# A change to a kernel

A Trainium2 kernel in Tile. Each change is traced through the code before it is run; then its result is given, and at the end why.

## The inputs

From the reference program:

~~~python
D_MODEL = 1024
BATCH = 1
SEQ = 2048
DEPTH = 1
CTX_LEN = 256
GRID_W = 64
D_MIX = 2 * D_MODEL
W_BR = D_MIX // 4
NORM_EPS = 1e-6
HY_ORDER = 2
HY_EMB = 33
HY_BANDS = (HY_EMB - 1) // 2
HY_HID = 64
HY_SHORT = 3
HY_TARGET = 1e-2
HY_MIN_DECAY = math.log(HY_TARGET) / 1.5
HY_MAX_DECAY = math.log(HY_TARGET) / 0.3
HY_EPS = 1e-6
RG_HEADS = 8
RG_HD = W_BR // RG_HEADS
RG_C = 8.0
RG_CONV = 4
HG_DK = 128
HG_HEADS = W_BR // HG_DK
HG_CHUNK = 64
M2_HD = 64
M2_HEADS = W_BR // M2_HD
M2_GROUPS = 2
M2_STATE = 128
M2_CONV = 4
M2_CHUNK = 64
M2_XBC = W_BR + 2 * M2_GROUPS * M2_STATE
PIECES = (3 * W_BR, W_BR, W_BR, W_BR, W_BR, W_BR, W_BR, W_BR, W_BR, M2_XBC, M2_HEADS, W_BR)
IN_COLS = sum(PIECES)
SPLIT_IDX = tuple(int(v) for v in np.cumsum(PIECES)[:-1])
kernel_name = 'hybrid_hyena_rglru_hgrn2_ssd_prefix'
_first_inputs = setup_inputs
_narrow_inputs = setup_inputs
~~~

The reference program's inputs, by name, type and shape:

~~~text
x: float32 [1, 2048, 1024]
c: float32 [1, 1024]
ctx: float32 [1, 256, 1024]
c_ctx: float32 [1024]
w_mod: float32 [1, 1024, 3072]
b_mod: float32 [1, 3072]
norm_w: float32 [1, 1024]
w_in: float32 [1, 1024, 7176]
w_out: float32 [1, 2048, 1024]
hy_conv_w: float32 [1, 3, 1536]
hy_conv_b: float32 [1, 1536]
hy_w1: float32 [1, 33, 64]
hy_b1: float32 [1, 64]
hy_w2: float32 [1, 64, 64]
hy_b2: float32 [1, 64]
hy_w3: float32 [1, 64, 2048]
hy_freq: float32 [1, 64]
hy_skip: float32 [1, 2, 512]
rg_conv_w: float32 [1, 2, 4, 512]
rg_conv_b: float32 [1, 2, 512]
rg_wa: float32 [1, 2, 8, 64, 64]
rg_ba: float32 [1, 2, 512]
rg_wx: float32 [1, 2, 8, 64, 64]
rg_bx: float32 [1, 2, 512]
rg_lam: float32 [1, 2, 512]
hg_lb: float32 [1, 2, 512]
hg_norm_w: float32 [1, 512]
m2_conv_w: float32 [1, 2, 4, 1024]
m2_conv_b: float32 [1, 2, 1024]
m2_dt_bias: float32 [1, 2, 8]
m2_a_log: float32 [1, 2, 8]
m2_d: float32 [1, 2, 8]
m2_norm_w: float32 [1, 512]
final_norm_w: float32 [1024]
~~~

## The kernel

This version passes the check below. Parts that the changes do not touch are left out, as marked.

~~~python
import math
from contextlib import ExitStack
from itertools import chain
import numpy as np
import concourse.bass as bass
import concourse.tile as tile
from concourse import mybir
from concourse._compat import with_exitstack
F32 = mybir.dt.float32
F32R = mybir.dt.float32r
I32 = mybir.dt.int32
BF16 = mybir.dt.bfloat16
AF = mybir.ActivationFunctionType
ALU = mybir.AluOpType
AX = mybir.AxisListType
PSUM = bass.MemoryType.PSUM
DRAM = bass.MemoryType.DRAM
D = 1024
KD = D // 128
NL = 2048
NC = 256
NT = NC + NL
W = 512
CH = 128
EPS = 1e-6
C_HY, C_GHY, C_RG, C_GRG, C_Q, C_FF, C_FB, C_V, C_GHG, C_XBC, C_DT, C_GM2 = (
    0, 1536, 2048, 2560, 3072, 3584, 4096, 4608, 5120, 5632, 6656, 6664)
def _layout():
    rows = {}
    n = 0
    for name, r in (
        ("c", 8), ("c_ctx", 8), ("b_mod", 24), ("norm_w", 8),
        ("hy_conv_w", 36), ("hy_conv_b", 12),
        ("rg_conv_w", 32), ("rg_conv_b", 8), ("rg_ba", 8), ("rg_bx", 8), ("rg_lam", 8),
        ("m2_conv_w", 64), ("m2_conv_b", 16), ("hg_lb", 8), ("hy_skip", 8),
    ):
        rows[name] = (n, r)
        n += r
    return rows, n
PROWS, NPROWS = _layout()
NPT = (NPROWS + 127) // 128
def host_constants():
    f = np.float32
    n = NL
    t = np.linspace(0.0, 1.0, n, dtype=f)[:, None]
    bands = np.linspace(1e-4, 15, 16, dtype=f)[None]
    ang = f(2.0 * math.pi / n) * np.arange(n, dtype=f)[:, None] * bands
    emb = np.concatenate([t, np.cos(ang), -np.sin(ang)], axis=-1).T
    zt = np.zeros((2, 64, n // 2))
    zt[:, :33] = emb.reshape(33, 2, n // 2).transpose(1, 0, 2)
    lo, hi = math.log(1e-2) / 1.5, math.log(1e-2) / 0.3
    deltas = np.abs(np.linspace(lo, hi, W, dtype=f))
    win = np.exp(-t * deltas).T
    win = np.concatenate([win, np.zeros((W, 1))], axis=1)
    n2 = np.arange(128)[:, None, None]
    k1 = np.arange(17)[None, :, None]
    k2 = np.arange(128)[None, None, :]
    ph = 2.0 * math.pi * ((n2 * (k1 + 32 * k2)) % 4096) / 4096.0
    ec, es = np.cos(ph), np.sin(ph)
    ef = np.stack([ec, es, -es], axis=2)
    eg = np.stack([ec, es - ec, -es - ec], axis=2)
    for k in (0, 16):
        eg[:, k] = np.stack([0.0 * ec[:, k], ec[:, k], -es[:, k]], axis=1)
    wk = np.where((np.arange(17) == 0) | (np.arange(17) == 16), 1.0, 2.0)[None, :, None] / 4096.0
    ict, ist = np.transpose(ec, (2, 1, 0)) * wk, np.transpose(es, (2, 1, 0)) * wk
    ei = np.stack([ict, ist, -ist], axis=2)
    d1 = np.zeros((8, 16, 32, 8))
    dk = np.zeros((4, 32, 32, 4))
    d2 = np.zeros((32, 4, 4, 16))
    n1 = np.arange(16)
    for j in range(32):
# ... lines 72 to 83 left out
    gt = (s[:, None] > s[None, :])
    lvl = np.zeros((2, 4, 32, 6, 32))
    u = np.arange(32)
    lvl[:, :, :, 0, :] = np.eye(32)
# ... lines 88 to 94 left out
    return {
        "k_zt": g(zt.reshape(128, n // 2)), "k_win": g(win),
        "k_ef": g(ef), "k_eg": g(eg), "k_ei": g(ei),
        "k_d1": g(d1.reshape(128, 256)), "k_d2": g(d2.reshape(128, 64)),
        "k_dk": g(dk.reshape(128, 128)),
        "k_tri": g(np.stack([ident, le, gt, le.T, gt.T], axis=1)),
        "k_t64": g(np.stack([le & near, gt & near, le.T & near, gt.T & near], axis=1)),
        "k_lvl": g(lvl.reshape(2, 128, 6 * 32).transpose(1, 0, 2)),
    }
def weave(*streams, stop=False):
    live = [[g, 0.0, total] for g, total in streams]
    while live:
        s = min(live, key=lambda t: t[1] / t[2])
        cost = next(s[0], None)
        if cost is not None:
            s[1] += max(cost, 1e-3)
            continue
        if stop and s[0] is streams[0][0]:
            return
        live.remove(s)
# ... lines 115 to 128 left out
def pipelined(streams):
    live = []
    for s in chain(streams, [None] * 8):
        live = ([s] if s is not None else []) + live
        kept = []
        for g in live:
            c = next(g, None)
            if c is not None:
                kept.append(g)
                yield c
        live = kept
def run(*streams):
    for g in streams:
        for _ in g:
            pass
class Kern:
    def __init__(self, ctx, tc, a):
        self.ctx, self.tc, self.nc, self.a = ctx, tc, tc.nc, a
        self.const = self.pool(ctx, "const")
        self.mid = None
        self.dr = ctx.enter_context(tc.tile_pool(name="dr", bufs=1, space=DRAM))
        self.pmap, self.turn, self.ready = {}, {}, {}
        self.silu = True
        self.evac = self.nc.scalar.copy
    def pool(self, e, name, bufs=1, side="left"):
        return e.enter_context(self.tc.tile_pool(name=name, bufs=bufs, side=side, reuse_waits="tile"))
    def banks(self, e, name, side, tags, more=False, **names):
        p = e.enter_context(self.tc.tile_pool(name=name, bufs=1, space=PSUM, side=side, reuse_waits="tile"))
        for n, t in chain(((t, t) for t in tags), names.items()):
            old = self.pmap.get(n, [])
            self.pmap[n] = [(p, t, tags[t])] * tags[t] + (old if more else [])
            if more:
                e.callback(self.pmap.__setitem__, n, old)
    def pst(self, name):
        slots = self.pmap[name]
        self.turn[name] = i = self.turn.get(name, -1) + 1
        p, tag, n = slots[i % len(slots)]
        return p.tile([128, 512], F32, tag=tag, name=name, bufs=n)
    def dt(self, name, shape):
        return self.dr.tile(list(shape), F32, tag=name, name=name)
    def mm(self, out, lhsT, rhs, start, stop):
        self.nc.tensor.matmul(out=out, lhsT=lhsT, rhs=rhs, start=start, stop=stop)
    def mm3(self, out, l, r, first, last):
        (lh, ll), (rh, rl) = l, r
        self.mm(out, lh, rh, first, False)
        self.mm(out, lh, rl, False, False)
        self.mm(out, ll, rh, False, last)
    def tr(self, out, in_):
        self.nc.tensor.transpose(out=out, in_=in_, identity=self.ident)
    def params(self):
        nc, a, const = self.nc, self.a, self.const
        tri = const.tile([128, 5, 128], F32, name="tri")
        nc.sync.dma_start(out=tri, in_=a["k_tri"])
        self.ident = tri[:, 0, :]
        self.tri = tri
        lvl = self.mid.tile([128, 2, 6, 32], F32, name="lvl")
        nc.sync.dma_start(out=lvl, in_=a["k_lvl"].rearrange("p d (l t) -> p d l t", l=6))
        self.lvl = lvl
        ones = const.tile([128, 128], F32, name="ones")
        nc.vector.memset(ones, 1.0)
        self.ones = ones
        cols = const.tile([128, NPT * 128], F32, name="cols")
        with ExitStack() as e:
            p = self.pool(e, "prm")
            for i in range(NPT):
                r = min(128, NPROWS - i * 128)
                t = p.tile([128, 128], F32, name=f"prow{i}")
                nc.sync.dma_start(out=t[:r], in_=a["params"][i * 128:i * 128 + r])
                q = self.pst("prt")
                nc.tensor.transpose(out=q[:, :r], in_=t[:r], identity=self.ident[:r, :r])
                nc.scalar.copy(out=cols[:, i * 128:i * 128 + r], in_=q[:, :r])
        self.cols = cols
        self.epsb = const.tile([128, 1], F32, name="epsb")
        nc.vector.memset(self.epsb, EPS)
    def col(self, name, i=0, n=None):
        o, r = PROWS[name]
        return self.cols[:, o + i:o + i + (n or 1)]
    def bcast_rows(self, dst, src, n):
        for o in range(0, n, 512):
            m = min(512, n - o)
            q = self.pst("bc")
            self.mm(q[:, :m], self.ones[0:1, :], src[0:1, o:o + m], True, True)
            self.nc.scalar.copy(out=dst[:, o:o + m], in_=q[:, :m])
    def rstd(self, out, ss, inv_n, pool, w, tag):
        nc = self.nc
        v = pool.tile([128, w], F32, tag=f"{tag}v", name=f"{tag}v")
        r = pool.tile([128, w], F32, tag=f"{tag}r", name=f"{tag}r")
        t = pool.tile([128, w], F32, tag=f"{tag}t", name=f"{tag}t")
        nc.vector.tensor_scalar(out=v, in0=ss, scalar1=inv_n, scalar2=EPS, op0=ALU.mult, op1=ALU.add)
        nc.scalar.activation(out=r, in_=v, func=AF.Sqrt)
        nc.vector.reciprocal(out=r, in_=r)
        nc.vector.tensor_tensor(out=t, in0=r, in1=r, op=ALU.mult)
        nc.vector.tensor_tensor(out=t, in0=t, in1=v, op=ALU.mult)
        nc.vector.tensor_scalar(out=t, in0=t, scalar1=-0.5, scalar2=1.5, op0=ALU.mult, op1=ALU.add)
        nc.vector.tensor_tensor(out=out, in0=r, in1=t, op=ALU.mult)
    def modulation(self, p):
        nc, a, const = self.nc, self.a, self.const
        self.sc = const.tile([128, 8, 2], F32, name="sc")
        self.sh = const.tile([128, 8, 2], F32, name="sh")
        self.gb = const.tile([128, D], F32, name="gb")
        cond = p.tile([128, 8, 32], F32, name="cond")
        nc.vector.memset(cond, 0.0)
        o, _ = PROWS["c"]
        sg = p.tile([128, 16], F32, name="csg")
        nc.scalar.activation(out=sg, in_=self.cols[:, o:o + 16], func=AF.Silu)
        nc.vector.tensor_copy(out=cond[:, :, 0:2], in_=sg.rearrange("p (s k) -> p k s", s=2))
        brow = p.tile([1, D], F32, name="brow")
        nc.sync.dma_start(out=brow, in_=a["b_mod"][0:1, 2 * D:3 * D])
        cols = p.tile([128, 32], F32, name="mcol")
        self.sel = p.tile([128, 1], F32, name="msel")
        nc.vector.tensor_reduce(
            out=self.sel, in_=self.ident.rearrange("p (k s) -> p k s", s=32)[:, :, 0:1].rearrange("p k s -> p (k s)"),
            op=ALU.add, axis=AX.X)
        for j in range(24):
            wt = p.tile([128, 8, 128], F32, tag="wm", name="wm", bufs=4)
# ... lines 244 to 248 left out
            r = p.tile([128, 128], F32, tag="mrow", name="mrow", bufs=2)
            nc.scalar.copy(out=r, in_=q[:, :128])
            if j < 16:
                t = q[:, 128:256]
                self.tr(t, r)
                tv = t.rearrange("p (k s) -> p s k", s=32)[:, 0:2]
                nc.vector.tensor_reduce(out=cols[:, 2 * j:2 * j + 2], in_=tv, op=ALU.add, axis=AX.X)
            else:
                c = slice((j - 16) * 128, (j - 15) * 128)
# ... lines 258 to 270 left out
    def h_tiles(self, n, pool, name):
        return [pool.tile([128, 8, n], F32R, tag=f"{w}{n}", name=f"{w}{name}", bufs=1) for w in ("hi", "lo")]
    def load_h(self, h, src, t0, n, s, xp):
        nc = self.nc
        hi, lo = h
        for u in range(0, n, 256):
            xt = [xp.tile([128, D], F32, tag="x", name="x", bufs=4) for i in range(2)]
            ss = xp.tile([128, 4], F32, tag="ss", name="ss", bufs=2)
            rs = xp.tile([128, 2], F32, tag="rs", name="rs", bufs=2)
            for i in range(2):
                nc.sync.dma_start(out=xt[i], in_=src[t0 + u + i * 128:t0 + u + (i + 1) * 128, :])
                for c in range(2):
                    sq = xp.tile([128, 2, 256], F32, tag="h", name="sq", bufs=2)
# ... lines 284 to 291 left out
            for k in range(0, 8, 2):
                q = self.pst("xT")
                t = xp.tile([128, 2, 256], F32, tag="h", name="h", bufs=2)
# ... lines 295 to 303 left out
                eng.tensor_tensor(
                    out=lo[:, k:k + 2, u:u + 256], in0=t, in1=hi[:, k:k + 2, u:u + 256], op=ALU.subtract)
                yield 0.44
    def spill(self):
        d = self.dt
        self.HY = [d(f"HY{i}", [W, NL]) for i in range(3)]
        self.G1 = d("G1", [128, 4, NL])
        self.U2 = d("U2", [128, 4, NT])
        self.G3 = d("G3", [128, 4, NL])
        self.Q = d("Q", [128, 4, NT])
        self.Z = [d("ZF", [128, 4, NT]), d("ZB", [128, 4, NT])]
        self.V = d("V", [NT, W])
        self.G8 = d("G8", [NL, W])
        self.X9 = d("X9", [128, 8, NT])
        self.DT = d("DT", [NT, 8])
        self.G11 = d("G11", [NL, W])
    def weights(self, c0, n, wp):
        nc = self.nc
        if c0 in self.ready:
            return self.ready.pop(c0)
        raw = wp.tile([128, 8, 260], F32, tag="wraw", name="wraw", bufs=1)
        nc.sync.dma_start(
            out=raw[:, :, :n], in_=self.a["w_in"][0, :, c0:c0 + n].rearrange("(k p) c -> p k c", p=128))
        hi = wp.tile([128, 8, 260], F32R, tag="whi", name="whi")
        lo = wp.tile([128, 8, 260], F32R, tag="wlo", name="wlo")
        self.evac(out=hi[:, :, :n], in_=raw[:, :, :n])
        nc.gpsimd.tensor_tensor(out=lo[:, :, :n], in0=raw[:, :, :n], in1=hi[:, :, :n], op=ALU.subtract)
        return hi, lo
    def gate(self, out, q):
        nc = self.nc
        if self.silu:
            nc.scalar.activation(out=out, in_=q, func=AF.Silu)
            return
        nc.scalar.activation(out=out, in_=q, func=AF.Sigmoid)
        nc.vector.tensor_tensor(out=out, in0=out, in1=q, op=ALU.mult)
    def conv_cm(self, c0, j):
        nc = self.nc
        def emit(w, block):
            (hi, lo), u0, n = block
            wh, wl = w
            t0 = u0 - NC
            first, last = t0 == 0, t0 + n == NL
            for r in (j, j + 1):
                q = self.pst("pq")
# ... lines 348 to 352 left out
                u = self.yp.tile([128, n + 4], F32, tag="hu", name="hu")
# ... lines 354 to 363 left out
                y = self.yp.tile([128, n + 4], F32, tag="hv", name="hv")[:, a:b]
                cw = lambda t: self.hcw[:, t, r:r + 1]
                nc.scalar.activation(out=y, in_=u[:, a + 1:b + 1], func=AF.Identity, scale=cw(1), bias=cw(3))
                for t in (0, 2):
# ... lines 368 to 371 left out
                    z = self.yp.tile([128, n + 4], F32, tag="hz", name="hz")[:, a:b]
# ... lines 373 to 375 left out
                if r >= 8:
                    g = self.yp.tile([128, n + 4], F32, tag="hg", name="hg")[:, a:b]
# ... lines 378 to 382 left out
    def cm(self, c0, j, dst, ep, gate=False, ctx=True, base=0):
        nc = self.nc
        def emit(w, block):
            (hi, lo), u0, n = block
            wh, wl = w
            for e in range(2):
# ... lines 389 to 394 left out
                st = ep.tile([128, 512], F32, tag="st", name="st")
# ... lines 396 to 403 left out
        def emit(w, block):
            (hi, lo), u0, nt = block
            wh, wl = w
            for i in range(nt // 128):
                q = self.pst("pt")
                t = slice(i * 128, (i + 1) * 128)
                for k in range(8):
                    self.mm3(q[:, :n], (hi[:, k, t], lo[:, k, t]), (wh[:, k, :n], wl[:, k, :n]), k == 0, k == 7)
                    if k < 7:
                        yield 0.33
                put(u0 + i * 128, q)
                yield 0.33
# ... lines 416 to 442 left out
    def cost(tasks, blocks):
        return sum(10.4 * b[2] / 512 for t in tasks for b in blocks if t[2] or b[1] >= NC)
    def columns(self, ep):
        nc = self.nc
        def put_v(o):
            def f(u, q):
                st = ep.tile([128, 260], F32, tag="sv", name="sv")
                self.evac(out=st[:, :256], in_=q[:, :256])
                nc.sync.dma_start(out=self.V[u:u + 128, o:o + 256], in_=st[:, :256])
            return f
        def put_gate(dst, wrow, o):
            def f(u, q):
                st = ep.tile([128, 260], F32, tag="sv", name="sv")
                self.gate(st[:, :256], q[:, :256])
                nc.gpsimd.tensor_tensor(out=st[:, :256], in0=st[:, :256], in1=wrow[:, o:o + 256], op=ALU.mult)
                nc.sync.dma_start(out=dst[u - NC:u - NC + 128, o:o + 256], in_=st[:, :256])
            return f
        def put_dg(u, q):
            st = ep.tile([128, 260], F32, tag="sv", name="sv")
            nc.scalar.copy(out=st[:, 0:8], in_=q[:, 0:8])
            nc.sync.dma_start(out=self.DT[u:u + 128, :], in_=st[:, 0:8])
            if u >= NC:
                self.gate(st[:, 8:260], q[:, 8:260])
                nc.sync.dma_start(out=self.G11[u - NC:u - NC + 128, 0:252], in_=st[:, 8:260])
        def put_g2(u, q):
            st = ep.tile([128, 260], F32, tag="sv", name="sv")
            self.gate(st, q[:, :260])
            nc.sync.dma_start(out=self.G11[u - NC:u - NC + 128, 252:512], in_=st)
# ... lines 471 to 484 left out
    def row(self, t, ap, name):
        n = t.shape[1]
        with ExitStack() as e_:
            p = self.pool(e_, f"row{name}")
            r = p.tile([1, n], F32, name=f"r{name}")
            self.nc.sync.dma_start(out=r, in_=ap)
            self.bcast_rows(t, r, n)
    def hy_mlp(self, hold, window):
        nc, a, tc = self.nc, self.a, self.tc
        self.hs = [hold.tile([128, NL], F32R, name=f"hs{i}") for i in range(2)]
        self.w3h = hold.tile([128, 4 * W], F32R, name="w3h")
        self.w3l = hold.tile([64, 4 * W], F32R, name="w3l")
        with ExitStack() as e_:
            p = self.pool(e_, "fl", side="right")
            zt = p.tile([128, NL // 2], F32, name="zt")
            nc.sync.dma_start(out=zt, in_=a["k_zt"])
            ws = p.tile([128, 259], F32, name="mlp")
            nc.sync.dma_start(out=ws, in_=a["mlp"])
            w1, w2, bf = ws[:, 0:128], ws[:, 128:256], ws[:, 256:259]
            w3 = p.tile([128, 4 * W], F32, name="w3")
            for e in range(2):
                nc.sync.dma_start(out=w3[e * 64:(e + 1) * 64, :], in_=a["hy_w3"][0])
            window(0)
            nc.gpsimd.tensor_copy(out=self.w3h, in_=w3)
            fb = p.tile([128, 2], F32, name="fb")
            nc.vector.tensor_scalar(out=fb, in0=bf[:, 0:2], scalar1=bf[:, 2:3], scalar2=None, op0=ALU.mult)
            nc.gpsimd.tensor_tensor(out=self.w3l, in0=w3[:64], in1=self.w3h[:64], op=ALU.subtract)
            h = p.tile([128, NL // 2], F32, name="h1")
            for layer in range(2):
                for b in range(2):
                    s = slice(b * 512, (b + 1) * 512)
                    q = self.pst("fq")
                    self.mm(q, *((w2, h[:, s]) if layer else (w1, zt[:, s])), True, True)
                    x = p.tile([128, 512], F32, tag="fx", name="fx", bufs=2)
                    kk = p.tile([128, 512], F32, tag="fk", name="fk", bufs=2)
                    nc.scalar.activation(
                        out=x, in_=q, func=AF.Identity, scale=bf[:, 2:3], bias=fb[:, layer:layer + 1])
                    if layer == 0:
                        self.sin(h[:, s], x, kk)
                        continue
                    o = x
                    self.sin(o, x, kk)
                    hi = p.tile([128, 512], F32R, tag="fh", name="fh", bufs=2)
                    lo = p.tile([128, 512], F32R, tag="fg", name="fg", bufs=2)
                    nc.scalar.copy(out=hi, in_=o)
                    nc.vector.tensor_tensor(out=lo, in0=o, in1=hi, op=ALU.subtract)
                    for e in range(2):
                        r = slice(e * 64, (e + 1) * 64)
                        c = slice(e * 1024 + b * 512, e * 1024 + (b + 1) * 512)
                        nc.scalar.copy(out=self.hs[0][0:64, c], in_=hi[r])
                        nc.vector.tensor_copy(out=self.hs[0][64:128, c], in_=lo[r])
            nc.gpsimd.tensor_copy(out=self.hs[1][:, 0:1], in_=self.hs[0][:, 0:1])
            nc.gpsimd.tensor_copy(out=self.hs[1][:, 1:1024], in_=self.hs[0][:, NL - 1:1024:-1])
            nc.vector.tensor_copy(out=self.hs[1][:, 1024:], in_=self.hs[0][:, 1024:0:-1])
    def hy_taps(self, z, win, o, ct):
        nc = self.nc
        ab = z.tile([128, 8], F32, tag="ab", name="ab", bufs=2)
        i = o * 4 + ct
        for n, (d, b) in enumerate(((0, 1), (1, 0), (1, 1), (0, 0))):
            t = z.tile([128, 1024], F32, tag="taps", name="taps", bufs=3)
            c0 = o * 2 * W + d * W + ct * 128
            for e in range(2):
                r = slice(b * 1024 + e * 512, b * 1024 + (e + 1) * 512)
                q = self.pst("fq")
                self.mm(q, self.w3h[:, c0:c0 + 128], self.hs[d][:, r], True, False)
                self.mm(q, self.w3l[:, c0:c0 + 128], self.hs[d][:64, r], False, True)
                w = win[:, NL - r.start:NL - r.stop:-1] if d else win[:, r]
                nc.vector.tensor_tensor(out=t[:, e * 512:(e + 1) * 512], in0=q, in1=w, op=ALU.mult)
                yield 0.86
            j = z.tile([128, 1024], BF16, tag="fj", name="fj", bufs=1)
            nc.scalar.activation(out=j, in_=t, func=AF.Abs, accum_out=ab[:, n:n + 1])
            if n == 3:
                nc.vector.tensor_reduce(out=ab[:, 4:5], in_=ab[:, 0:4], op=ALU.add, axis=AX.X)
                nc.vector.tensor_scalar(out=ab[:, 5:6], in0=ab[:, 4:5], scalar1=1e-6, scalar2=None, op0=ALU.add)
                nc.vector.reciprocal(out=self.hnr[:, i:i + 1], in_=ab[:, 5:6])
                nc.vector.scalar_tensor_tensor(
                    out=t[:, 0:1], in0=ab[:, 5:6], scalar=self.col("hy_skip", i), in1=t[:, 0:1],
                    op0=ALU.mult, op1=ALU.add)
            nc.sync.dma_start(out=self.KT[o][ct][:, d * NL + b * 1024:d * NL + (b + 1) * 1024], in_=t)
        yield 0.0
    def conv_setup(self):
        nc = self.nc
        nc.vector.tensor_copy(out=self.hcw[:, 0:3], in_=self.col("hy_conv_w", 0, 36).rearrange("p (t j) -> p t j", t=3))
        nc.vector.tensor_copy(out=self.hcw[:, 3], in_=self.col("hy_conv_b", 0, 12))
        nc.vector.tensor_tensor(
            out=self.hcw[:, :, 4:12], in0=self.hcw[:, :, 4:12],
            in1=self.hnr.unsqueeze(1).to_broadcast([128, 4, 8]), op=ALU.mult)
    def hy_load(self, z, u, i):
        if u < 8:
            src = self.KT[u % 2][u // 2].rearrange("(g c) (m n) -> (c m) g n", c=4, m=32)
            self.zz[u, i] = z.tile([128, 16, 128], F32, tag="zz", name="zz", bufs=3)
            self.nc.sync.dma_start(out=self.zz[u, i], in_=src[:, i * 16:i * 16 + 16])
    def hy_spectrum(self, z, eg, dk, u):
        nc = self.nc
        o, cq = u % 2, u // 2
        A = z.tile([128, 32, 128], F32, tag="A", name="A", bufs=1)
        for g in range(0, 32, 4):
            if g % 16 == 0:
                self.hy_load(z, u + (g + 16) // 32, 1 - g // 16)
                zz = self.zz[u, g // 16]
            q = self.pst("f1")
            for i in range(4):
                self.mm(q[:, i * 128:(i + 1) * 128], zz[:, g % 16 + i, :], dk, True, True)
            out = A[:, :, g * 4:g * 4 + 16].rearrange("p j (g c) -> p g j c", c=4)
            in_ = q.rearrange("p (g j c) -> p g j c", g=4, j=32)
            if g % 8:
                nc.vector.tensor_copy(out=out, in_=in_)
            else:
                nc.scalar.copy(out=out, in_=in_)
            yield 0.87
        for k in (0, 16) + tuple(range(1, 16)):
            jr, ji = self.jj(k)
            if k % 3 == 1 and k < 16:
                S = z.tile([128, 3, 128], F32, tag="AS", name="AS", bufs=2)
                nc.gpsimd.tensor_tensor(
                    out=S, in0=A[:, 2 * k:2 * k + 5:2], in1=A[:, 2 * k + 1:2 * k + 6:2], op=ALU.add)
# ... lines 601 to 607 left out
            ks = z.tile([128, 2, 128], F32, tag="ks", name="ks", bufs=4)
            if ji is None:
                nc.scalar.copy(out=ks, in_=q3[:, 1:3])
            else:
                t = z.tile([128, 128], F32, tag="kt", name="kt", bufs=2)
# ... lines 613 to 618 left out
    def jj(k1):
        return (0, None) if k1 == 0 else (1, None) if k1 == 16 else (2 * k1, 2 * k1 + 1)
    def sin(self, out, x, k):
        nc = self.nc
        big = 1.5 * 2.0 ** 23
        c1 = 6.28125
        nc.vector.tensor_scalar(out=k, in0=x, scalar1=1.0 / (2 * math.pi), scalar2=big, op0=ALU.mult, op1=ALU.add)
        nc.vector.tensor_scalar(out=k, in0=k, scalar1=big, scalar2=None, op0=ALU.subtract)
        for c in (c1, 2 * math.pi - c1):
            nc.vector.scalar_tensor_tensor(out=x, in0=k, scalar=-c, in1=x, op0=ALU.mult, op1=ALU.add)
        pi = float(np.nextafter(np.float32(math.pi), np.float32(0)))
        nc.vector.tensor_scalar(out=x, in0=x, scalar1=pi, scalar2=-pi, op0=ALU.min, op1=ALU.max)
        nc.scalar.activation(out=out, in_=x, func=AF.Sin)
    def fft1(self, A, c0, zs, d1, eng):
        nc = self.nc
        q = self.pst("f1")
        for i, zt in enumerate(zs):
            self.mm(q[:, i * 256:(i + 1) * 256], zt, d1, True, True)
        n = len(zs)
        dst = A[:, :, c0:c0 + 8 * n].rearrange("p j (g c) -> p g j c", c=8)
        src = q[:, :n * 256].rearrange("p (g j c) -> p g j c", g=n, j=32)
        if eng:
            nc.vector.tensor_copy(out=dst, in_=src)
        else:
            nc.scalar.copy(out=dst, in_=src)
    def hy_fft(self, p, v, ea, pa):
        nc, a = self.nc, self.a
        self.BH = self.dt("BH", [W, NL])
        zview = lambda t, i: t[i * 32:(i + 1) * 32, :].rearrange("(g c) (m n) -> (c m) g n", c=8, m=16)
        d1 = p.tile([128, 256], F32, name="d1")
        nc.sync.dma_start(out=d1, in_=a["k_d1"])
        d2 = p.tile([128, 64], F32, name="d2")
        nc.sync.dma_start(out=d2, in_=a["k_d2"])
        for hf in range(2):
            A = pa.tile([128, 32, 256], F32, tag="A", name="A")
            B = p.tile([128, 64, 32, 4], F32, tag="B", name="B")
            for i in range(8):
                z = v.tile([128, 4, 128], F32, tag="z", name="z")
# ... lines 657 to 666 left out
    def hy_freq(self, hf, o, k1, v, A, B):
# ... lines 668 to 670 left out
        ks = v.tile([128, 2, 256], F32, tag="ks", name="ks")
        nc.sync.dma_start(out=ks, in_=self.KS[o][:, k1, :, ch])
        ef = v.tile([128, 3, 128], F32, tag="ef", name="ef")
        nc.sync.dma_start(out=ef, in_=a["k_ef"][:, k1])
        ei = v.tile([128, 3, 128], F32, tag="ei", name="ei")
# ... lines 676 to 683 left out
        t1 = v.tile([128, 2, 256], F32, tag="t1", name="t1")
        t2 = v.tile([128, 2, 256], F32, tag="t2", name="t2")
        y = v.tile([128, 2, 256], F32, tag="y", name="y")
        kb = lambda s: ks[:, s].unsqueeze(1).to_broadcast([128, 2, 256])
        nc.vector.tensor_tensor(out=t1, in0=x3, in1=kb(0), op=ALU.mult)
        nc.vector.tensor_tensor(out=t2, in0=x3, in1=kb(1), op=ALU.mult)
        nc.gpsimd.tensor_tensor(out=y[:, 0], in0=t1[:, 0], in1=t2[:, 1], op=ALU.subtract)
        nc.gpsimd.tensor_tensor(out=y[:, 1], in0=t1[:, 1], in1=t2[:, 0], op=ALU.add)
        yield 1.73
# ... lines 693 to 705 left out
    def hy_back(self, hf, o, i, v, A, B, d1, d2, zview):
        nc = self.nc
        xg = v.tile([128, 4, 128], F32, tag="xg", name="xg")
        nc.sync.dma_start(out=xg, in_=zview(self.HY[o + 1], hf * 8 + i))
        T = v.tile([128, 2, 512], F32, tag="T", name="T")
# ... lines 711 to 722 left out
        z = v.tile([128, 4, 128], F32, tag="z", name="z")
# ... lines 724 to 731 left out
    def exp(self, out, y, pool, shape, tag):
        nc = self.nc
        n = pool.tile(shape, F32, tag=f"{tag}n", name=f"{tag}n")
        s = pool.tile(shape, I32, tag=f"{tag}s", name=f"{tag}s")
        stt = lambda o, i, c, j, o0, o1: nc.vector.scalar_tensor_tensor(
            out=o, in0=i, scalar=c, in1=j, op0=o0, op1=o1)
        ts = lambda o, i, c0, c1, o0, o1: nc.vector.tensor_scalar(
            out=o, in0=i, scalar1=c0, scalar2=c1, op0=o0, op1=o1)
        magic = 1.5 * 2.0 ** 23
        ts(n, y, math.log2(math.e), magic, ALU.mult, ALU.add)
        nc.vector.tensor_scalar(out=n, in0=n, scalar1=magic, scalar2=None, op0=ALU.subtract)
        ts(s, n, 2.0 ** 23, 127 * 2.0 ** 23, ALU.mult, ALU.add)
        stt(y, n, -0.693359375, y, ALU.mult, ALU.add)
        stt(y, n, 0.693359375 - math.log(2.0), y, ALU.mult, ALU.add)
        yield 0.1
        nc.vector.tensor_scalar(out=n, in0=y, scalar1=1.0 / 5040, scalar2=None, op0=ALU.mult)
        for f in (720, 120, 24, 6, 2, 1):
            stt(n, n, 1.0 / f, y, ALU.add, ALU.mult)
        stt(out, n, 1.0, s.bitcast(F32), ALU.add, ALU.mult)
        yield 0.1
    def softplus(self, out, x, pool, shape, tag):
        nc = self.nc
        t = lambda n: pool.tile(shape, F32, tag=f"{tag}{n}", name=f"{tag}{n}")
        e, w, z = t("e"), t("w"), t("z")
        nc.scalar.activation(out=w, in_=x, func=AF.Abs)
        nc.vector.tensor_scalar(out=w, in0=w, scalar1=-1.0, scalar2=-87.0, op0=ALU.mult, op1=ALU.max)
        yield from self.exp(e, w, pool, shape, tag + "x")
        nc.vector.tensor_scalar(out=w, in0=e, scalar1=2.0, scalar2=None, op0=ALU.add)
        nc.vector.reciprocal(out=w, in_=w)
# ... lines 761 to 770 left out
    def rg_weights(self, pool):
        nc, a = self.nc, self.a
        self.rgw = pool.tile([128, 2, 2, 4, 128], F32, name="rgw", bufs=1)
        nc.gpsimd.memset(self.rgw, 0.0)
        for g, nm in enumerate(("rg_wa", "rg_wx")):
            for e in range(2):
                for d in range(2):
                    nc.sync.dma_start(
                        out=self.rgw[e * 64:(e + 1) * 64, g, d, :, e * 64:(e + 1) * 64],
                        in_=a[nm][0, d].rearrange("(t e) i j -> e i t j", e=2)[e])
    def rg_setup(self):
        nc, const = self.nc, self.const
        self.rgs = const.tile([128, 2, 8], F32, name="rgs")
        with ExitStack() as e_:
            p = self.pool(e_, "rgp")
            x = p.tile([128, 8], F32, name="rlx")
            sp = p.tile([128, 8], F32, name="rlsp")
            nc.vector.tensor_scalar(
                out=x, in0=self.col("rg_lam", 0, 8), scalar1=-1.0, scalar2=None, op0=ALU.mult)
            run(self.softplus(sp, x, p, [128, 8], "rl"))
            nc.vector.tensor_scalar(out=self.rgs[:, 0], in0=sp, scalar1=-8.0, scalar2=None, op0=ALU.mult)
            nc.vector.tensor_scalar(out=self.rgs[:, 1], in0=sp, scalar1=4.0, scalar2=None, op0=ALU.mult)
    def rg(self, p):
        self.BR = self.dt("BR", [128, 4, NL])
        self.YR = self.dt("YR", [128, 4, NL])
        self.queued = None
        self.rgst = p.tile([128, 2, 4], F32, name="rgst", bufs=1)
# ... lines 798 to 806 left out
    def rg_front(self, p, d, t0, n):
        nc = self.nc
        lat = t0 >= 0
        seq0, seqn = (NC, NL) if lat else (0, NC)
        t0 = max(t0, 0)
        u = p.tile([128, 4, 515], F32, tag="ru", name="ru", bufs=1)
# ... lines 813 to 820 left out
        for c in range(4):
            if c % 2 == 0:
                xs.append(p.tile([128, 2, 512], F32, tag="rxc", name="rxc", bufs=4)[:, :, :n])
# ... lines 824 to 833 left out
    def queue(self, ins):
        if self.queued is not None:
            self.tc.add_manual_dep(
                ins.ins, self.queued.ins.name,
                mybir.DependencyInfo(mybir.DependencyClass.NoSync, mybir.DependencyReason.DATA))
        self.queued = ins
    def rg_unit(self, p, st):
        nc = self.nc
        d, t0, n, lat, xs = st
        T = lambda nm, b: p.tile([128, 2, 512], F32, tag=nm, name=nm, bufs=b)[:, :, :n]
        rs, aas = [], []
        for c in range(4):
# ... lines 846 to 849 left out
            gi = p.tile([128, 512], F32, tag="rgi", name="rgi", bufs=2)[:, :n]
# ... lines 851 to 889 left out
    def hg_setup(self):
        nc, const = self.nc, self.mid
        self.hlb = const.tile([128, 2, 8], F32, name="hlb")
        lb, om = self.hlb[:, 0], self.hlb[:, 1]
        x = self.col("hg_lb", 0, 8)
        with ExitStack() as e_:
            p = self.pool(e_, "hgp")
            e = p.tile([128, 8], F32, name="hle")
            sm = p.tile([128, 8], F32, name="hls")
            nc.vector.tensor_tensor(out=e, in0=x, in1=x, op=ALU.subtract)
            nc.scalar.activation(out=e, in_=e, func=AF.Exp)
            nc.vector.reciprocal(out=sm, in_=e)
            nc.vector.tensor_tensor(out=e, in0=e, in1=sm, op=ALU.mult)
            nc.vector.tensor_tensor(out=lb, in0=e, in1=e, op=ALU.subtract)
            nc.vector.tensor_scalar(out=om, in0=lb, scalar1=-1.0, scalar2=1.0, op0=ALU.mult, op1=ALU.add)
        self.att = [const.tile([128, 4, 128], F32, name=f"att{d}") for d in range(2)]
        for t in self.att:
            nc.gpsimd.memset(t, 0.0)
        self.YF = self.dt("YF", [NL, W])
        self.YH = self.dt("YH", [NL, W])
        self.hss = self.const.tile([128, 16, 4], F32, name="hss")
        self.S = {}
# ... lines 912 to 927 left out
    def hg_front(self, p, hd, d, u0, n):
# ... lines 929 to 934 left out
        z = p.tile([128, 512], F32, tag="gz", name="gz")[:, :n]
        nc.sync.dma_start(out=z, in_=self.Z[d][:, hd, u0:u0 + n])
        v = p.tile([128, 4, 128], F32, tag="gv", name="gv")[:, :m]
        nc.sync.dma_start(out=v, in_=self.V[u0:u0 + n, hc].rearrange("(c s) e -> s c e", s=128))
        X = p.tile([128, 2, 512], F32, tag="gX", name="gX")
        tot = p.tile([128, 1024], F32, tag="gt", name="gt")
# ... lines 941 to 946 left out
        if lat:
            q = p.tile([128, 512], F32, tag="gq", name="gq")
# ... lines 949 to 953 left out
    def hg_levels(self, p, st):
# ... lines 955 to 957 left out
        if lat:
            lq = [self.pst("lq0"), self.pst("lq1")]
            aq = self.pst("aq")
            w = p.tile([128, 6, 4, 32], F32, tag="gw", name="gw", bufs=1)
            def level(l):
                lv = lq[l // 3].rearrange("p (l c t) -> p l c t", l=4, t=32)
                for c in range(m):
                    for b in range(4):
                        s = slice(c * 128 + b * 32, c * 128 + b * 32 + 32)
                        self.mm(lv[b * 32:(b + 1) * 32, l % 3, c, :], X[:, ik, s], X[:, iq, s], True, True)
                return m * 4 * 0.023
            def masked(e):
                nc.vector.tensor_tensor(
                    out=w[:, 3 * e:3 * e + 3, :m],
                    in0=lq[e].rearrange("p (l c t) -> p l c t", l=4, t=32)[:, :3, :m],
                    in1=self.lvl[:, d, 3 * e:3 * e + 3].unsqueeze(2).to_broadcast([128, 3, m, 32]), op=ALU.mult)
            def top(h):
                for c in range(m):
                    for b in range(0, 128, 2 * h):
                        s0, t0 = (b, b + h) if d == 0 else (b + h, b)
                        self.mm(aq[s0:s0 + h, c * 128 + t0:c * 128 + t0 + h],
                                X[:, ik, c * 128 + s0:c * 128 + s0 + h],
                                X[:, iq, c * 128 + t0:c * 128 + t0 + h], True, True)
                return 0.25
# ... lines 982 to 1005 left out
        if lat:
            at = self.att[d]
            a32 = p.tile([128, 4, 32], F32, tag="ga", name="ga")
            nc.vector.tensor_reduce(
                out=a32[:, :m], in_=w[:, :, :m].rearrange("p l c t -> p c t l"), op=ALU.add, axis=AX.X)
            for b in range(4):
                s = slice(b * 32, (b + 1) * 32)
# ... lines 1013 to 1018 left out
    def hg_back(self, p, st):
# ... lines 1020 to 1025 left out
        kt = p.tile([128, 4, 128], F32, tag="gk", name="gk")[:, :m]
# ... lines 1027 to 1035 left out
        for c in order:
            s = slice(c * 128, (c + 1) * 128)
            S = Ss[c] = self.S.get((hd, d))
            S2 = p.tile([128, 128], F32, tag="gS", name="S", bufs=6)
            if c == order[-1]:
                S2 = self.mid.tile([128, 128], F32, tag=f"S{hd}{d}", name="S", bufs=2)
# ... lines 1042 to 1047 left out
        if lat:
# ... lines 1049 to 1058 left out
            y = p.tile([128, 4, 128], F32, tag="gy", name="gy")
# ... lines 1060 to 1064 left out
            else:
                nc.sync.dma_start(out=y[:, :m], in_=yd(self.YF))
                nc.vector.tensor_tensor(out=y[:, :m], in0=y[:, :m], in1=ov[:, :m], op=ALU.add)
                sq = p.tile([128, 128], F32, tag="gs", name="gs")
# ... lines 1069 to 1073 left out
    def m2_conv(self, p):
# ... lines 1075 to 1077 left out
        for j in range(8):
            ctx = j < 6
            u = nxt
            for d in range(2):
                cw = lambda t: self.col("m2_conv_w", d * 32 + t * 8 + j)
                for t0, n in ([(-1, NC)] if ctx else []) + [(0, 1024), (1024, 1024)]:
                    b0 = 3 if t0 < 0 else 6 + NC + t0
                    y = p.tile([128, 1024], F32, tag="my", name="my", bufs=5)[:, :n]
# ... lines 1086 to 1098 left out
    def m2_load(self, p, j):
        nc = self.nc
        u = p.tile([128, NT + 9], F32, tag="mu", name="mu", bufs=2)
# ... lines 1102 to 1105 left out
        raw = p.tile([128, NL], F32, tag="mr", name="mr", bufs=1)
# ... lines 1107 to 1111 left out
    def m2_setup(self, p):
        nc, a = self.nc, self.a
        nch = NT // CH
        N = 8 * nch
        self.MP = self.dt("MP", [128, 10 * N + 16])
        T = lambda n, *sh: p.tile(list(sh), F32, name=n)
# ... lines 1118 to 1145 left out
        nc.vector.tensor_scalar(
            out=al, in0=bc[:, 16:32], scalar1=-87.0, scalar2=89.0, op0=ALU.max, op1=ALU.min)
        yield from self.exp(ea, al, p, [128, 16], "me")
        nc.vector.tensor_scalar(out=ea, in0=ea, scalar1=-1.0, scalar2=None, op0=ALU.mult)
        rows = (slice(0, 36), slice(64, 100))
# ... lines 1151 to 1170 left out
        for r, st in zip(rows, (1, -1)):
            v = at[r][:, :, ::st]
            nc.vector.tensor_tensor(out=v[:, :, 1:], in0=cs[r][:, :, 1:], in1=cs[r][:, :, :63], op=ALU.subtract)
            nc.vector.tensor_copy(out=v[:, :, 0:1], in_=cs[r][:, :, 0:1])
        tt = T("mtt", 128, 8)
# ... lines 1176 to 1204 left out
        for d, st in enumerate((1, -1)):
            for e in range(2):
                for o, z0, n in ((2, 0, 16), (0, 48, 2)):
                    nc.vector.tensor_tensor(
                        out=tf[:, d, e, o:o + n][:, ::st], in0=sc[:, d, z0 + e + 1:z0 + e + 2 * n:2],
                        in1=sc[:, d, z0 + e:z0 + e + 2 * n - 1:2], op=ALU.subtract)
        tx = T("mtx", 8, 4 * N)
        nc.vector.tensor_tensor(
# ... lines 1213 to 1229 left out
    def m2_load_setup(self, const):
        nc = self.nc
        nch = NT // CH
        N = 8 * nch
        mp = const.tile([128, 10 * N + 16], F32, name="mpr")
# ... lines 1235 to 1239 left out
        R = lambda nm: [const.tile([128, nch, 8], F32R, name=f"{nm}{d}") for d in range(2)]
        self.mAh, self.mAl = R("mAh"), R("mAl")
        for d in range(2):
            A = mp[:, 5 * d * N:(5 * d + 1) * N].rearrange("p (q h) -> p q h", h=8)
            nc.gpsimd.tensor_copy(out=self.mAh[d], in_=A)
            nc.gpsimd.tensor_tensor(out=self.mAl[d], in0=A, in1=self.mAh[d], op=ALU.subtract)
        self.trir = const.tile([128, 5, 128], F32R, name="trir")
        nc.gpsimd.tensor_copy(out=self.trir, in_=self.tri)
        self.MS = {}
        self.YM0 = self.dt("YM0", [NL, W])
        self.YM = self.dt("YM", [NL, W])
    def m2_scan(self, p):
        seq = [(0, 0), (0, 1), (1, 1), (1, 0)] + [(0, q) for q in range(2, 18)] + [(1, q) for q in range(17, 1, -1)]
        nxt = yield from self.m2_front(p, *seq[0])
        for i in range(len(seq)):
            st, nxt = nxt, None
            if i + 1 < len(seq):
                nxt = yield from self.m2_front(p, *seq[i + 1])
            yield from self.m2_back(p, st)
    def m2_front(self, p, d, q):
        nc = self.nc
        lat = q >= 2
        if (q % 2 == 0) == (d == 0):
            nj = 8 if lat else 6
            self.cx = p.tile([128, 8, 256], F32, tag="cx", name="cx")
            nc.sync.dma_start(
                out=self.cx[:, :nj], in_=self.XC[d][:, :nj, q // 2 * 256:q // 2 * 256 + 256])
        X = self.cx[:, :, q % 2 * 128:(q % 2 + 1) * 128]
# ... lines 1268 to 1270 left out
        if lat:
            R = [p.tile([128, 8, 128], F32R, tag=f"cR{i}", name="cR") for i in range(2)]
# ... lines 1273 to 1281 left out
        xd = p.tile([128, 512], F32, tag="cxd", name="cxd")
        nc.vector.tensor_tensor(out=h3(xd), in0=h3(xq), in1=hb(self.mdt[d][:, q]), op=ALU.mult)
        xw = p.tile([128, 512], F32, tag="cxw", name="cxw")
        nc.gpsimd.tensor_tensor(out=h3(xw), in0=h3(xd), in1=hb(self.mED[d][:, q]), op=ALU.mult)
        bt = p.tile([128, 256], F32, tag="cbt", name="cbt")
# ... lines 1287 to 1289 left out
        if lat:
            y = p.tile([128, 512], F32, tag="cy", name="cy")
# ... lines 1292 to 1294 left out
            gm = p.tile([128, 2, 128], F32, tag="cgm", name="cgm")
# ... lines 1296 to 1298 left out
            L = p.tile([128, 8, 128], F32, tag="cL", name="cL")
            for g in range(2):
                hs = slice(g * 4, g * 4 + 4)
                sq = self.pst("sq")
                for i, r in enumerate(R):
                    self.mm(sq, self.trir[:, 2 if d == 0 else 4], r[:, hs].rearrange("p h t -> p (h t)"), i == 0, i == 1)
                nc.scalar.activation(out=L[:, hs].rearrange("p h t -> p (h t)"), in_=sq, func=AF.Exp)
                nc.vector.tensor_tensor(
                    out=L[:, hs], in0=L[:, hs], in1=gm[:, g].unsqueeze(1).to_broadcast([128, 4, 128]), op=ALU.mult)
                yield 0.6
        return d, q, lat, X, xd, xw, bt, y, L
    def m2_back(self, p, st):
# ... lines 1311 to 1314 left out
        S = self.MS.get(d)
        if lat:
# ... lines 1317 to 1319 left out
            t = p.tile([128, 512], F32, tag="ct", name="ct")
# ... lines 1321 to 1327 left out
            if d == 1:
                t2 = p.tile([128, 512], F32, tag="ct2", name="ct2")
# ... lines 1330 to 1339 left out
        S2 = p.tile([128, 512], F32, tag=f"cS{d}", name="cS")
# ... lines 1341 to 1347 left out
    def out_rows(self, r):
        self.fw, self.m2w = r.tile([128, D], F32, name="fw"), r.tile([128, W], F32, name="m2w")
        self.row(self.fw, self.a["final_norm_w"].unsqueeze(0), "fw")
        self.row(self.m2w, self.a["m2_norm_w"][0:1, :], "m2w")
        self.wo = {}
    def out_weights(self, p, v, ks):
        nc, a = self.nc, self.a
        for k in ks:
            wh = p.tile([128, D], F32R, name=f"woh{k}")
            wl = p.tile([128, D], F32R, name=f"wol{k}")
            w = v.tile([128, D], F32, tag="xr", name="wr")
            nc.sync.dma_start(out=w, in_=a["w_out"][0, k * 128:(k + 1) * 128, :])
            nc.vector.tensor_tensor(out=w, in0=w, in1=self.gb, op=ALU.mult)
            nc.scalar.copy(out=wh, in_=w)
            (nc.vector if k % 2 else nc.gpsimd).tensor_tensor(out=wl, in0=w, in1=wh, op=ALU.subtract)
            self.wo[k] = wh, wl
            yield 1.0
    def out_tiles(self, x, out, v, order, rest):
        nc = self.nc
        self.hrs = v.tile([128, 64], F32, name="hrs", bufs=1)
        self.rstd(self.hrs, self.hss.rearrange("p t h -> p (t h)"), 1.0 / 128, v, 64, "hr")
        T = lambda nm, n=W, bufs=2: v.tile([128, n], F32, tag=nm, name=nm, bufs=bufs)
# ... lines 1370 to 1399 left out
    def out_source(self, v, j, i):
        nc = self.nc
        t = slice(i * 128, (i + 1) * 128)
        T = lambda nm, n=W, bufs=2: v.tile([128, n], F32, tag=nm, name=nm, bufs=bufs)
# ... lines 1404 to 1435 left out
        hi = v.tile([128, W], F32R, tag="bh", name="bh", bufs=6)
        lo = v.tile([128, W], F32R, tag="bl", name="bl", bufs=6)
        nc.scalar.copy(out=hi, in_=b)
        (nc.vector if j >= 2 else nc.gpsimd).tensor_tensor(out=lo, in0=b, in1=hi, op=ALU.subtract)
        return hi, lo
@with_exitstack
def tile_hybrid_mixer(ctx, tc, a, out):
    K = Kern(ctx, tc, a)
# ... lines 1444 to 1446 left out
    K.mid = K.pool(md, "mid")
# ... lines 1448 to 1451 left out
    A, B = [A0, A1], [B0, B1]
    def load(blk):
        blk[0] = K.h_tiles(512, hp[(blk[1] - NC) // 512 % 2], "l")
        yield from K.load_h(blk[0], x, blk[1] - NC, 512, 0, xp[0])
    K.hgw = K.const.tile([128, W], F32, name="hgw")
    K.edge = K.const.tile([128, 12, 2], F32, name="edge")
    K.hnr = K.const.tile([128, 8], F32, name="hnr")
    K.hcw = K.const.tile([128, 4, 12], F32, name="hcw")
    with ExitStack() as e:
        K.banks(e, "ps0", "left", {"sb": 5}, fq="sb", f1="sb", kq="sb")
        fs, z = K.pool(e, "fs"), K.pool(e, "fz")
        K.KS = [K.dt(f"KS{o}", [128, 17, 2, W]) for o in range(2)]
        K.KT = [[K.dt(f"KT{o}{ct}", [128, 2 * NL]) for ct in range(4)] for o in range(2)]
        eg = fs.tile([128, 17, 3, 128], F32, name="egk")
        dk = fs.tile([128, 128], F32, name="dk")
        K.zz = {}
        spectrum = lambda u: K.hy_spectrum(z, eg, dk, u)
        with ExitStack() as r, ExitStack() as m:
            hold, tp = K.pool(r, "hold", side="right"), K.pool(r, "ft", side="right")
            K.win = {}
            def window(ct):
                K.win[ct] = tp.tile([128, NL + 1], F32, tag="win", name="win")
                nc.sync.dma_start(out=K.win[ct], in_=a["k_win"][ct * 128:(ct + 1) * 128])
            K.hy_mlp(hold, window)
            K.params()
            def taps(u):
                if u % 2 == 0 and u:
                    window(u // 2)
                yield from K.hy_taps(tp, K.win[u // 2], u % 2, u // 2)
            mod = K.modulation(K.pool(m, "mod"))
            weave((chain(taps(0), taps(1)), 14.0), (mod, 1.6), stop=True)
            nc.sync.dma_start(out=dk, in_=a["k_dk"])
            nc.sync.dma_start(out=eg, in_=a["k_eg"])
            K.hy_load(z, 0, 0)
            K.row(K.hgw, a["hg_norm_w"][0:1, :], "hgw")
            K.spill()
            K.hg_setup()
            K.rg_setup()
            for u in range(6):
# ... lines 1491 to 1503 left out
    with ExitStack() as e:
        cp = K.pool(e, "hc")
        C = [None, 0, 256]
        def load_c():
            C[0] = K.h_tiles(256, cp, "c")
            yield from K.load_h(C[0], cx, 0, 256, 1, xp[0])
        run(K.project(part, [A0, C, A1], wp, head=(chain(load_c(), load(A1)), 6.0), then=ghy[0]))
# ... lines 1511 to 1519 left out
        K.silu = False
        K.yp, K.conv = K.pool(e, "yc", 2), nc.vector
        weave((K.hg_scan(p, ctxs + fwd[:8]), 8 * 6.0 + 8 * 0.7),
              (K.project(part, A, wp, then=gates[0]), K.cost(part, A)))
    K.silu = True
    with ExitStack() as e:
        xp[0] = K.pool(e, "hx2")
        run(K.project(gates, A, wp, tail=(load(B0), 4.0)))
# ... lines 1528 to 1533 left out
        K.evac = nc.vector.tensor_copy
        p = K.pool(e, "rg", 2)
        K.rg_weights(p)
        weave((K.rg(p), 66.0), (K.project(hg, B, wp, then=xbc[0]), K.cost(hg, B)))
# ... lines 1538 to 1541 left out
        K.silu, K.evac = False, nc.scalar.copy
        K.yp, K.conv = K.pool(e, "yc", 2), nc.gpsimd
        weave((K.hg_scan(p, fwd[8:] + bwd), 24 * 6.0), (K.project(part, B, wp, then=rest[0]), K.cost(part, B)))
    md.close()
    K.silu, K.evac = True, nc.scalar.copy
# ... lines 1547 to 1551 left out
        K.yp, K.conv = K.pool(e, "yc", 2), nc.gpsimd
# ... lines 1553 to 1576 left out
_OUT = "out_0_dram"
def kernel(**inputs):
# ... lines 1579 to 1583 left out
    w1, w2 = named["hy_w1"][0], named["hy_w2"][0]
    mlp = np.zeros((128, 259), w1.dtype)
    for e in range(2):
        mlp[e * 64:e * 64 + 33, e * 64:e * 64 + 64] = w1
# ... lines 1588 to 1590 left out
    arrays["mlp"] = mlp
    arrays["params"] = np.concatenate([named[k].reshape(-1, 128) for k in PROWS], axis=0)
    arrays.update(host_constants())
    arrays = {f"in_{k}_dram": v for k, v in arrays.items()}
    nc = bacc.Bacc("TRN2", target_bir_lowering=False, num_devices=1)
    a = {}
    for k, v in arrays.items():
        a[k[3:-5]] = nc.dram_tensor(k, v.shape, mybir.dt.from_np(v.dtype), kind="ExternalInput").ap()
    out = nc.dram_tensor(_OUT, (1, NL, D), F32, kind="ExternalOutput").ap()
# ... lines 1600 to 1604 left out
~~~

## The check

Each version is built for the chip and then run in the instruction-level simulator with its race detector on. The run must end, and the outputs must be finite and agree with the reference within bounds. A version can fail by a data race, a semaphore race, a deadlock, NaN or inf, wrong values, a read of memory that it has not written, or a refusal by the build. The simulator fills memory that was never written with NaN and refuses most reads of bytes that still belong to an earlier tile. Tile gives a tile its slot at its first write; tiles of one tag take their slots in the order in which the code first writes them, while other ready work may be reordered; a deadlock over slots is found when the kernel is built.

## Change 1, to the kernel above

~~~diff
--- before.py
+++ after.py
@@ -50,8 +50,8 @@
     zt[:, :33] = emb.reshape(33, 2, n // 2).transpose(1, 0, 2)
     lo, hi = math.log(1e-2) / 1.5, math.log(1e-2) / 0.3
     deltas = np.abs(np.linspace(lo, hi, W, dtype=f))
-    win = np.exp(-t * deltas).T
-    win = np.concatenate([win, np.zeros((W, 1))], axis=1)
+    win = np.concatenate([np.exp(-t[:512] * deltas).T, np.exp(-t[512:513] * deltas).T] +
+                         [np.exp(-t[i:i + 1] * deltas).T for i in range(0, n, 512)], axis=1)
     n2 = np.arange(128)[:, None, None]
     k1 = np.arange(17)[None, :, None]
     k2 = np.arange(128)[None, None, :]
@@ -533,7 +533,8 @@
                         c = slice(e * 1024 + b * 512, e * 1024 + (b + 1) * 512)
                         nc.scalar.copy(out=self.hs[0][0:64, c], in_=hi[r])
                         nc.vector.tensor_copy(out=self.hs[0][64:128, c], in_=lo[r])
-            nc.gpsimd.tensor_copy(out=self.hs[1][:, 0:1], in_=self.hs[0][:, 0:1])
+            nc.gpsimd.tensor_tensor(
+                out=self.hs[1][:, 0:1], in0=self.hs[0][:, 0:1], in1=self.hs[0][:, 0:1], op=ALU.subtract)
             nc.gpsimd.tensor_copy(out=self.hs[1][:, 1:1024], in_=self.hs[0][:, NL - 1:1024:-1])
             nc.vector.tensor_copy(out=self.hs[1][:, 1024:], in_=self.hs[0][:, 1024:0:-1])
     def hy_taps(self, z, win, o, ct):
@@ -548,8 +549,10 @@
                 q = self.pst("fq")
                 self.mm(q, self.w3h[:, c0:c0 + 128], self.hs[d][:, r], True, False)
                 self.mm(q, self.w3l[:, c0:c0 + 128], self.hs[d][:64, r], False, True)
-                w = win[:, NL - r.start:NL - r.stop:-1] if d else win[:, r]
-                nc.vector.tensor_tensor(out=t[:, e * 512:(e + 1) * 512], in0=q, in1=w, op=ALU.mult)
+                w, f = (win[:, 512:0:-1], 516 - r.start // 512) if d else (win[:, 0:512], 513 + r.start // 512)
+                nc.vector.scalar_tensor_tensor(
+                    out=t[:, e * 512:(e + 1) * 512], in0=q, scalar=win[:, f:f + 1], in1=w,
+                    op0=ALU.mult, op1=ALU.mult)
                 yield 0.86
             j = z.tile([128, 1024], BF16, tag="fj", name="fj", bufs=1)
             nc.scalar.activation(out=j, in_=t, func=AF.Abs, accum_out=ab[:, n:n + 1])
@@ -580,8 +583,9 @@
         A = z.tile([128, 32, 128], F32, tag="A", name="A", bufs=1)
         for g in range(0, 32, 4):
             if g % 16 == 0:
-                self.hy_load(z, u + (g + 16) // 32, 1 - g // 16)
                 zz = self.zz[u, g // 16]
+                if g:
+                    self.hy_load(z, u + 1, 0)
             q = self.pst("f1")
             for i in range(4):
                 self.mm(q[:, i * 128:(i + 1) * 128], zz[:, g % 16 + i, :], dk, True, True)
@@ -592,6 +596,7 @@
             else:
                 nc.scalar.copy(out=out, in_=in_)
             yield 0.87
+        self.hy_load(z, u + 1, 1)
         for k in (0, 16) + tuple(range(1, 16)):
             jr, ji = self.jj(k)
             if k % 3 == 1 and k < 16:
@@ -1470,7 +1475,7 @@
             hold, tp = K.pool(r, "hold", side="right"), K.pool(r, "ft", side="right")
             K.win = {}
             def window(ct):
-                K.win[ct] = tp.tile([128, NL + 1], F32, tag="win", name="win")
+                K.win[ct] = tp.tile([128, 517], F32, tag="win", name="win")
                 nc.sync.dma_start(out=K.win[ct], in_=a["k_win"][ct * 128:(ct + 1) * 128])
             K.hy_mlp(hold, window)
             K.params()
@@ -1482,7 +1487,8 @@
             weave((chain(taps(0), taps(1)), 14.0), (mod, 1.6), stop=True)
             nc.sync.dma_start(out=dk, in_=a["k_dk"])
             nc.sync.dma_start(out=eg, in_=a["k_eg"])
-            K.hy_load(z, 0, 0)
+            for i in range(2):
+                K.hy_load(z, 0, i)
             K.row(K.hgw, a["hg_norm_w"][0:1, :], "hgw")
             K.spill()
             K.hg_setup()
~~~

### Trace

1. Hunks in order.
- `host_constants`: `k_win` goes from [512, 2049] to a concatenation of 512 columns, one column and four columns.
- `hy_mlp`: column 0 of `hs[1]` becomes a GpSimd subtraction of `hs[0][:, 0:1]` from itself.
- `hy_taps`: the PSUM tap block is multiplied by a [128, 1] column of `win` and by a 512-column slice, with `scalar_tensor_tensor`.
- `hy_spectrum`, first part: `zz` is picked first, and only g = 16 loads `(u + 1, 0)`.
- `hy_spectrum`, after the g loop: `(u + 1, 1)` is loaded.
- `window`: the tile shrinks to [128, 517].
- Main body: both halves of unit 0 are loaded before the loop. Tag `zz` keeps three slots.

2. Host shapes. `t` is [2048, 1] and `deltas` is [512], so `np.exp(-t[:512] * deltas).T` is [512, 512]. The `t[512:513]` term is [512, 1]. `range(0, n, 512)` gives 0, 512, 1024 and 1536, hence four more columns. The list sum joins six arrays along axis 1: 512 + 1 + 4 = 517. The tile is `[128, 517]`, and the DMA takes rows `ct * 128:(ct + 1) * 128` of an array declared from `v.shape`. For ct = 3 the rows are 384 to 511. The shapes agree. The lines that define `g` are left out; the array is passed through it as before.

3. Forward window, d = 0. `r.start = b * 1024 + e * 512`, and `f = 513 + r.start // 512`.
- Start 0: f = 513, holding exp(-t[0]δ).
- Start 1024: f = 515, holding exp(-t[1024]δ).
- Start 1536: f = 516, holding exp(-t[1536]δ).

Element i of `win[:, 0:512]` is exp(-t[i]δ). `t` is evenly spaced from 0, so t[i] + t[start] = t[start + i] up to rounding. The product is the old `win[:, r]`. The largest δ is about 15.35, so the smallest value is near 2e-7, with no underflow. Rounding of the exponent costs about 1e-6 relative.

4. Reverse window, d = 1. The old element i was column `NL - r.start - i`. The new slice `win[:, 512:0:-1]` has columns 512 down to 1, which is 512 elements, and element i stands for t[512 - i]. The factor index is `516 - r.start // 512`.
- Start 0: f = 516, t[1536] + t[512 - i] = t[2048 - i]. Old: 2048 - i.
- Start 512: f = 515, giving 1536 - i. Old: 1536 - i.
- Start 1536: f = 513, giving 512 - i. Old: 512 - i.

They all agree except start 0, i = 0. The old column 2048 was zero, and the new product is exp(-(2048/2047)δ), which is not zero. Does a nonzero tap now enter the kernel there?

5. That tap is `q[:, 0]` for d = 1, b = 0, e = 0. Both matmuls take `self.hs[d][:, r]` or its first 64 rows, whose column 0 is now x - x. `hs[0][:, 0:1]` is written for b = 0, e = 0 by `nc.scalar.copy(out=self.hs[0][0:64, c], in_=hi[r])` and by the vector copy to rows 64 to 127. These are copies of sine results, so finite. The difference is 0 on all 128 partitions, the matmuls give 0 for finite weights, and the scaled tap is 0. The zero has moved from the window into the operand.

6. Is another reader of `hs[1][:, 0]` harmed? The printed reads of `hs` are the copies and the subtraction in `hy_mlp`, which read `hs[0]`, and the matmuls in `hy_taps`. Columns 1 to 1023 come from 2047 to 1025 (1023 elements), and 1024 to 2047 come from 1024 to 1. All columns have a writer. The `hy_skip` addition touches `t[:, 0:1]` only for n = 3, which is (d, b) = (0, 0), where column 0 of `hs[0]` is intact.

7. Operand legality. The subtraction runs on GpSimd with all operands in SBUF, and its output is declared F32R, as the matmul operand was before. In `scalar_tensor_tensor`, `q` is the one PSUM tensor, `w` is in SBUF and the scalar is an fp32 [128, 1] SBUF column. The Trainium skill's PSUM page allows VectorE one tensor input from PSUM and does not count pointer scalars. `w` and the scalar both start at partition 0. The output is fp32 in SBUF, 512 wide like both inputs.

8. Order of window accesses. The scalar column and slice belong to the same tile, filled by one DMA, so Tile's tracked dependency covers both. With `win` on one slot, `window(1)` waits for readers of `window(0)`, which now include the scalar reads of the same instructions. The window shrinks from 8196 to 2068 bytes per partition; no tile grows.

9. `zz` lookups. Before the loop `(0, 0)` and `(0, 1)` exist. In u = 0, g = 0 picks `(0, 0)`; g = 16 picks `(0, 1)` and then loads `(1, 0)`; the end of the g loop loads `(1, 1)`. In u = 1 both are present. A middle unit, u = 4, loads `(5, 0)` and `(5, 1)`. For u = 7, `u + 1` is 8, and `if u < 8` skips both. The calls of `spectrum` are left out; the old code also required `(u + 1, 0)` from unit u's g = 16, after several yields, before unit u + 1 could start.

10. Could three slots deadlock? Written order: `(0,0)` slot 0, `(0,1)` slot 1, `(1,0)` slot 2, `(1,1)` slot 0. The last waits for the matmuls of g = 0 to 12 in unit 0, which stand earlier and do not need it. `(2,0)` takes slot 1, whose readers were g = 16 to 28 of unit 0, complete before unit 1's work is required. `(2,1)` takes slot 2 after unit 1's first half. Each wait points backwards in the code. A slow DMA can delay others on sync, but its awaited readers need only data loaded before it, so no cycle arises.

11. Could a load precede the store of its taps? `(0, 1)` reads `KT[0][0]`, like `(0, 0)`, after `weave((chain(taps(0), taps(1)), 14.0), ..., stop=True)`. That returns only when stream 0 is exhausted, so all four stores are traced. For later units, `(u + 1, 1)` comes after the load of `(u + 1, 0)`, which reads the same `KT` tensor at the unchanged g = 16 place; its stores had to be traced there already. The new point is later than that, so it adds no unwritten read. The half loaded is `i * 16` to `i * 16 + 16` of 32 groups, in bounds.

12. Weighing. The riskiest new access is the reverse product at start 0, i = 0, where the window no longer supplies zero; the self-subtraction into `self.hs[1][:, 0:1]` closes it. The other factors reproduce the old indices, the loads keep their writers, and three slots suffice. The forecast is a pass, with small doubt left for the omitted calls around the spectrum loop.

Verdict before the run: it passes the check (chance of passing: 93 in 100).

### Result

The version passed the check.

## Why change 1 passed

A near version read memory that it had not written, or went out of bounds:

~~~text
RuntimeError: Attempt to read data for sbuf tensor hnr_71 (id: 8) accessed memory that's partially uninitialized
~~~

From that version to this one:

~~~diff
--- before.py
+++ after.py
@@ -550,7 +550,7 @@
                 self.mm(q, self.w3h[:, c0:c0 + 128], self.hs[d][:, r], True, False)
                 self.mm(q, self.w3l[:, c0:c0 + 128], self.hs[d][:64, r], False, True)
-                w, i = (win[:, 512:0:-1], 3 - r.start // 512) if d else (win[:, 0:512], r.start // 512)
+                w, f = (win[:, 512:0:-1], 516 - r.start // 512) if d else (win[:, 0:512], 513 + r.start // 512)
                 nc.vector.scalar_tensor_tensor(
-                    out=t[:, e * 512:(e + 1) * 512], in0=q, scalar=win[:, 513 + i:514 + i], in1=w,
+                    out=t[:, e * 512:(e + 1) * 512], in0=q, scalar=win[:, f:f + 1], in1=w,
                     op0=ALU.mult, op1=ALU.mult)
                 yield 0.86
~~~

The place that could most easily break is the name of the factor index in `hy_taps`. There `i = o * 4 + ct` is set once, before the loops, and is used again at n == 3 in `self.hnr[:, i:i + 1]` and `self.col("hy_skip", i)`.

The near version assigned `i` in the e loop. At n == 3 the pair (d, b) is (0, 0) and the last e is 1, so `r.start` is 512 and `i` becomes 512 // 512 = 1. Each of the eight units would then write column 1 of `hnr` and leave columns 0 and 2 to 7 unwritten. The message names `hnr_71` as partially uninitialized. The reader is likely `conv_setup`, which takes all eight columns through `self.hnr.unsqueeze(1).to_broadcast([128, 4, 8])`.

The passing version names the factor index `f`, so `i` keeps 0 to 7 over the eight units. The rule is Python's rebinding of a local name, from the code; the message confirms the effect.

The values hold as well. `f` picks the column for `r.start` or its mirror, and the zero once held in column 2048 of the window now comes from the subtraction into `hs[1][:, 0:1]`.

On a chip. No chip run of this version is shown, and a pass in the simulator leaves that open.

The trace in hindsight. The forecast was right. Steps 3 to 5 settle the values: the factor columns reproduce the old window, and the lost zero is supplied by the subtraction. There is a gap: no step asks whether the new local name collides with `i = o * 4 + ct`, which `self.hnr[:, i:i + 1]` needs later, and that is where the near version failed. Steps 9 and 11 rested partly on the left-out calls of `spectrum`; the pass settles that those loads found free slots at the build and written taps in the simulator. Step 2 rested on the left-out `g`, settled likewise.

To carry over. When a change adds a local name inside a loop of a function, look for an earlier binding of that name which later lines in the function still use as an index. When a shortened table drops a zero entry, find which operand now supplies that zero.
